# A change to a kernel

A Trainium2 kernel in Tile. Each change is traced through the code before it is run; then its result is given, and at the end why.

## The inputs

From the reference program:

~~~python
D_MODEL = 1024
BATCH = 1
SEQ = 2048
DEPTH = 1
CONV_CH = D_MODEL // 4
CONV_GROUPS = 4
CONV_WIDTH = 31
RET_VDIM = 64
RET_KDIM = RET_VDIM // 2
RET_HEADS = (3 * D_MODEL // 8) // RET_VDIM
RET_CHUNK = 128
ATT_HDIM = 64
ATT_HEADS = (3 * D_MODEL // 8) // ATT_HDIM
DILATED_BRANCHES = ((128, 1), (512, 4), (2048, 16))
ATT_BLOCK = 128
N_BUCKETS = 32
MAX_DISTANCE = 2048
D_FF = 4 * D_MODEL
EPS = 1e-6
ROPE_BASE = 10000.0
NEG_INF = -1e30
RET_W = RET_HEADS * RET_VDIM
ATT_W = ATT_HEADS * ATT_HDIM
MIX_W = CONV_CH + RET_W + ATT_W
IN_SIZES = (2 * CONV_CH, RET_HEADS * RET_KDIM, RET_HEADS * RET_KDIM, RET_W, RET_W, ATT_W, ATT_W, ATT_W)
IN_W = sum(IN_SIZES)
IN_SPLITS = [sum(IN_SIZES[:i + 1]) for i in range(len(IN_SIZES) - 1)]
kernel_name = "hybrid_conv_retention_dilated_attn"
F32 = jnp.float32
_drawn_inputs = setup_inputs
def setup_inputs(seed: int = 0) -> dict:
    key = jax.random.key(seed)
    ks = jax.random.split(key, 15)
    nrm = lambda k, shape: jax.random.normal(k, shape, F32)
    return {
        "x": nrm(ks[0], (BATCH, SEQ, D_MODEL)),
        "norm1_g": 1.0 + 0.02 * nrm(ks[1], (DEPTH, D_MODEL)),
        "w_in": nrm(ks[2], (DEPTH, D_MODEL, IN_W)) * D_MODEL ** -0.5,
        "conv_w": nrm(ks[3], (DEPTH, CONV_WIDTH, CONV_CH)) * CONV_WIDTH ** -0.5,
        "conv_b": 0.02 * nrm(ks[4], (DEPTH, CONV_CH)),
        "conv_g": 1.0 + 0.02 * nrm(ks[5], (DEPTH, CONV_CH)),
        "ret_g": 1.0 + 0.02 * nrm(ks[6], (DEPTH, RET_W)),
        "q_g": 1.0 + 0.02 * nrm(ks[7], (DEPTH, ATT_HDIM)),
        "k_g": 1.0 + 0.02 * nrm(ks[8], (DEPTH, ATT_HDIM)),
        "w_out": nrm(ks[9], (DEPTH, MIX_W, D_MODEL)) * MIX_W ** -0.5,
        "norm2_g": 1.0 + 0.02 * nrm(ks[10], (DEPTH, D_MODEL)),
        "w_ff1": nrm(ks[11], (DEPTH, D_MODEL, D_FF)) * D_MODEL ** -0.5,
        "w_ff2": nrm(ks[12], (DEPTH, D_FF, D_MODEL)) * D_FF ** -0.5,
        "rel_bias": 0.1 * nrm(ks[13], (N_BUCKETS, ATT_HEADS)),
    }
def setup_inputs(seed=0):
    import zlib
    import numpy as np
    out = dict(_drawn_inputs(seed))
    spreads = {}
    factors = {'norm1_g': 3.174,
     'conv_b': 19.315,
     'conv_g': 60.84,
     'ret_g': 7.328,
     'q_g': 8.0,
     'k_g': 8.0,
     'norm2_g': 10.65,
     'rel_bias': 23.417}
    for name, (base, spread) in spreads.items():
        noise = np.random.default_rng([zlib.crc32(name.encode()), seed]).standard_normal(out[name].shape)
        drawn = base * np.exp(spread * noise) if base else spread * noise
        out[name] = __import__('jax').numpy.asarray(drawn.astype(out[name].dtype))
    for name, factor in factors.items():
        out[name] = (out[name] * factor).astype(out[name].dtype)
    return out
~~~

## The kernel

This version passes the check below. Parts that the changes do not touch are left out, as marked.

~~~python
import math
from contextlib import ExitStack
import numpy as np
import concourse.bass as bass
from concourse import mybir
from concourse._compat import with_exitstack
F32 = mybir.dt.float32
F32R = mybir.dt.float32r
I32 = mybir.dt.int32
AF = mybir.ActivationFunctionType
ALU = mybir.AluOpType
AX = mybir.AxisListType
PSUM = bass.MemoryType.PSUM
DRAM = bass.MemoryType.DRAM
P = 128
D = 1024
KT = D // P
S = 2048
NT = S // P
FF = 4096
NF = FF // P
CONV = 256
TAPS = 31
HEADS = 6
W3 = 384
EPS = 1e-6
DILS = (1, 4, 16)
BIG = 1e30
TW = 384
HALF = 1024
GRP = 2
LEAD = 2
GAP = 2
WB = 8
LATER = 1000
CONV_A = (1, 0, 1, 0, 1)
CH = 512
@with_exitstack
def kernel_body(ctx, tc, x, xT, w_in, g1, g2, conv_w, conv_b, conv_g, ret_g, qk_g,
                             w_out, w_ff1, w_ff2, rel_bias, ident_c, bands_c, rope_c, decay_c,
                             causal_c, groups_c, outT):
    nc = tc.nc
    const = ctx.enter_context(tc.tile_pool(name="const", bufs=1))
    small = ctx.enter_context(tc.tile_pool(name="small", bufs=4))
    dram = ctx.enter_context(tc.tile_pool(name="dram", bufs=1, space=DRAM))
    qkT_d = [[dram.tile([P, 2, CH], F32, name=f"qkT_d{p}_{c}") for c in range(4)] for p in range(3)]
    v_d = dram.tile([S, W3], F32, name="v_d")
    o_d = [[dram.tile([S, 132], F32, name=f"o_d{b}_{p}") for p in range(3)] for b in range(3)]
    mix_d = [[dram.tile([P, HALF], F32, name=f"mix_d{k}_{h}") for h in range(2)] for k in range(KT)]
    band_d = dram.tile([HEADS * 3, P * TW], F32, name="band_d")
    def load_const(src, shape, name):
        t = const.tile(shape, F32, name=name)
        nc.sync.dma_start(out=t[:], in_=src)
        return t
    ident = load_const(ident_c, [P, P], "ident")
    ones = const.tile([P, 1], F32, name="ones")
    nc.vector.memset(ones[:], 1.0)
    g1t = load_const(g1, [P, KT], "g1t")
    g2t = load_const(g2, [P, KT], "g2t")
    rstd = const.tile([P, NT], F32, name="rstd")
    rhalf = const.tile([P, NT], F32, name="rhalf")
    power = const.tile([P, 1], F32, name="power")
    nc.vector.memset(power[:], -0.5)
    def rsqrt(y, x, n):
        nc.gpsimd.tensor_tensor(out=y, in0=x, in1=power[:].to_broadcast([P, n]), op=ALU.pow)
    def bc(ap, shape, axis):
        return ap.unsqueeze(axis).to_broadcast(shape)
    psA = ctx.enter_context(tc.tile_pool(name="psA", bufs=2, space=PSUM))
    consA = ctx.enter_context(tc.tile_pool(name="consA", bufs=1))
    stage = ctx.enter_context(tc.tile_pool(name="stage", bufs=3))
    proj = ExitStack()
    cv1 = proj.enter_context(tc.tile_pool(name="cv1", bufs=1))
    wp = proj.enter_context(tc.tile_pool(name="wp", bufs=48))
    hp = proj.enter_context(tc.tile_pool(name="hp", bufs=6))
    xp = proj.enter_context(tc.tile_pool(name="xp", bufs=2))
    first = ExitStack()
    rp = first.enter_context(tc.tile_pool(name="rp", bufs=2, side="right"))
    glu = ExitStack()
    cvw = glu.enter_context(tc.tile_pool(name="cvw", bufs=16, side="right"))
    cvp = glu.enter_context(tc.tile_pool(name="cvp", bufs=2, side="right"))
    def load_a(src, shape, name, pool=consA):
        t = pool.tile(shape, F32, name=name)
        nc.sync.dma_start(out=t[:], in_=src)
        return t
    def split_weights(c0, n, pool, tag):
        hi, lo = [], []
        for k0 in range(0, KT, 2):
            raw = stage.tile([P, 2, 512], F32, tag="raw", name=f"wraw{c0}_{k0}")
            nc.sync.dma_start(out=raw[:, :, :n],
                              in_=w_in[k0 * P:(k0 + 2) * P, c0:c0 + n].rearrange("(u p) c -> p u c", p=P))
            for u in range(2):
                k = k0 + u
                a = pool.tile([P, n], F32R, tag=tag, name=f"whi{c0}_{k}")
                b = pool.tile([P, n], F32R, tag=tag, name=f"wlo{c0}_{k}")
                nc.scalar.activation(out=a[:], in_=raw[:, u, :n], func=AF.Copy, scale=g1t[:, k:k + 1])
                nc.vector.scalar_tensor_tensor(out=b[:], in0=raw[:, u, :n], scalar=g1t[:, k:k + 1],
                                               in1=a[:].bitcast(F32), op0=ALU.mult, op1=ALU.subtract)
                hi.append(a)
                lo.append(b)
        return hi, lo
    xsrc = xT.rearrange("(k p) t -> p k t", p=P)
    def load_x(i):
        xs = xp.tile([P, KT, P], F32, tag="xs", name="xs")
        nc.sync.dma_start(out=xs[:], in_=xsrc[:, :, P * i:P * (i + 1)])
        return xs
    def load_xn(i):
        xn = cvp.tile([P, D], F32, tag="xn", name="xn", bufs=1)
        nc.sync.dma_start(out=xn[:], in_=x[i * P:(i + 1) * P, :])
        return xn
    def split_x(xs):
        hh = hp.tile([P, KT, P], F32R, tag="h", name="hh")
        hl = hp.tile([P, KT, P], F32R, tag="h", name="hl")
        nc.scalar.activation(out=hh[:], in_=xs[:], func=AF.Copy)
        nc.vector.tensor_tensor(out=hl[:], in0=xs[:], in1=hh[:].bitcast(F32), op=ALU.subtract)
        return hh, hl
    def gemm(ps, hs, ws):
        hh, hl = hs
        wh, wl = ws
        for k in range(KT):
            for m, (a, b) in enumerate(((hh, wh), (hh, wl), (hl, wh))):
                nc.tensor.matmul(ps, a[:, k, :], b[k][:], start=(k == 0 and m == 0), stop=(k == KT - 1 and m == 2))
    def bias_bands():
        rb = cv1.tile([33, HEADS], F32, name="rb")
        nc.vector.memset(rb[:], 1.0)
        nc.sync.dma_start(out=rb[0:32, :], in_=rel_bias)
        for b in range(3):
            bands = rp.tile([33, TW], F32, tag="rqk", name="bands")
            nc.sync.dma_start(out=bands[:], in_=bands_c[:, b, :])
            for h in range(HEADS):
                pb = psA.tile([P, 512], F32, tag="pt", name="pb")
                nc.tensor.matmul(pb[:, :TW], rb[:, h:h + 1].to_broadcast([33, P]), bands[:],
                                 start=True, stop=True)
                bt = rp.tile([P, TW], F32, tag="rtmp", name="bt")
# ... lines 134 to 137 left out
    def prefetch(i):
        hq[i] = split_x(x_first.pop(0) if x_first else load_x(i))
    w_conv = split_weights(0, 2 * CONV, cvw, "cw")
    xn_first = [load_xn(0)]
    x_first.append(load_x(1))
    xn_first.append(load_xn(1))
    w_ret = [split_weights(512 + g * W3, W3, wp, "w") for g in range(3)]
    bias_bands()
    cwt = load_a(conv_w, [P, 2, TAPS], "cwt", cv1)
    cbt = load_a(conv_b, [P, 2], "cbt", cv1)
    cgh = load_a(conv_g, [P, 2], "cgh", cv1)
    nc.vector.tensor_scalar(out=cgh[:], in0=cgh[:], scalar1=0.5, scalar2=None, op0=ALU.mult)
    grp = load_a(groups_c[:, 0:2], [P, 2], "grp", cv1)
    cbufs = []
# ... lines 152 to 159 left out
    st8 = consA.tile([P, 2, 64], F32, name="st8")
    nc.vector.memset(st8[:], 0.0)
    def conv_chunk(c):
        cbuf = cbufs[c]
        accs = [cv1.tile([P, CH], F32, tag=f"acc{j}", name=f"acc{j}")[:] for j in range(2)]
        for w in range(TAPS):
            for j in range(2):
                src = cbuf[:, j, w:w + CH]
                if w == 0:
                    nc.vector.tensor_scalar(out=accs[j], in0=src, scalar1=cwt[:, j, 0:1],
                                            scalar2=cbt[:, j:j + 1], op0=ALU.mult, op1=ALU.add)
                else:
                    nc.vector.scalar_tensor_tensor(out=accs[j], in0=src, scalar=cwt[:, j, w:w + 1],
                                                   in1=accs[j], op0=ALU.mult, op1=ALU.add)
            if w % 3 == 2:
                yield
        for _ in range(2):
            yield
        pm = psA.tile([P, 512], F32, tag="o", name="pm")
        for j in range(2):
            sq = cv1.tile([P, CH], F32, tag="tc", name="sqc")[:]
            nc.scalar.activation(out=sq, in_=accs[j], func=AF.Square)
            for q in range(4):
                nc.tensor.matmul(pm[:, (j * 4 + q) * 2:(j * 4 + q) * 2 + 2], sq[:, q * P:(q + 1) * P],
                                 grp[:], start=True, stop=True)
        ms = small.tile([P, 16], F32, tag="msc", name="msc", bufs=2)
        nc.vector.tensor_scalar(out=ms[:], in0=pm[:, 0:16], scalar1=EPS, scalar2=None, op0=ALU.add)
        rc = small.tile([P, 16], F32, tag="rc", name="rc", bufs=2)
        rsqrt(rc[:], ms[:], 16)
        for _ in range(2):
            yield
        for j in range(2):
            pr = psA.tile([P, 512], F32, tag="pt", name="pr")
            for q in range(4):
                for g in range(2):
                    cc = (j * 4 + q) * 2 + g
                    nc.tensor.matmul(pr[g * 64:(g + 1) * 64, q * P:(q + 1) * P],
                                     rc[:, cc:cc + 1].to_broadcast([P, 64]), ident[:],
                                     start=True, stop=True)
            hn = accs[j]
            nc.vector.scalar_tensor_tensor(out=hn, in0=accs[j], scalar=cgh[:, j:j + 1], in1=pr[:],
                                           op0=ALU.mult, op1=ALU.mult)
            th = cv1.tile([P, CH], F32, tag="tc", name="thc")[:]
# ... lines 203 to 205 left out
            nc.sync.dma_start(out=mix_d[j][c // 2][:, (c % 2) * CH:(c % 2 + 1) * CH], in_=th)
        yield
    def conv_part(i):
        hs = hq[i]
        xn = xn_first[i] if i < 2 else load_xn(i)
        ms = small.tile([P, 1], F32, tag="ms1", name="ms")
        nc.scalar.activation(out=xn[:], in_=xn[:], func=AF.Square, accum_out=ms[:])
        nc.vector.tensor_scalar(out=ms[:], in0=ms[:], scalar1=1.0 / D, scalar2=EPS, op0=ALU.mult, op1=ALU.add)
        rsqrt(rstd[:, i:i + 1], ms[:], 1)
        nc.vector.tensor_scalar(out=rhalf[:, i:i + 1], in0=rstd[:, i:i + 1], scalar1=0.5, scalar2=None,
                                op0=ALU.mult)
        ps = psA.tile([P, 512], F32, tag="mm", name="ps")
        gemm(ps[:], hs, w_conv)
        aa = cvp.tile([P, CONV], F32, tag="aa", name="aa")
        nc.scalar.activation(out=aa[:], in_=ps[:, 0:CONV], func=AF.Copy, scale=rhalf[:, i:i + 1])
        th = cvp.tile([P, CONV], F32, tag="th", name="th")
        nc.scalar.activation(out=th[:], in_=ps[:, CONV:2 * CONV], func=AF.Tanh, scale=rhalf[:, i:i + 1])
        nc.vector.scalar_tensor_tensor(out=aa[:], in0=th[:], scalar=1.0, in1=aa[:],
                                       op0=ALU.add, op1=ALU.mult)
        yield
        pt = psA.tile([P, 512], F32, tag="pt", name="ptc")
        for j in range(2):
            nc.tensor.transpose(pt[:, j * P:(j + 1) * P], aa[:, j * P:(j + 1) * P], ident[:])
        if i % 4 == 0:
            cbuf = cv1.tile([P, 2, TAPS - 1 + CH], F32, tag="cbuf", name="cbuf", bufs=2)
            if i == 0:
                nc.vector.memset(cbuf[:, :, 0:TAPS - 1], 0.0)
            else:
                nc.gpsimd.tensor_copy(out=cbuf[:, :, 0:TAPS - 1], in_=cbufs[-1][:, :, CH:CH + TAPS - 1])
            cbufs.append(cbuf)
        t0 = TAPS - 1 + (i % 4) * P
        nc.scalar.activation(out=cbufs[-1][:, :, t0:t0 + P],
                             in_=pt[:, 0:2 * P].rearrange("p (j t) -> p j t", j=2), func=AF.Copy)
        if i % 4 == 3:
            conv_work.append(conv_chunk(i // 4))
        yield
    def retain(i):
        hs = hq[i]
        rs = rstd[:, i:i + 1]
        rt = rp.tile([P, 2, 2, 32], F32, tag="rt", name="rt")
        nc.sync.dma_start(out=rt[:], in_=rope_c[i * P:(i + 1) * P])
        ps = psA.tile([P, 512], F32, tag="mm", name="ps")
        gemm(ps[:, :W3], hs, w_ret[0])
        raw = rp.tile([P, W3], F32, tag="raw", name="rraw", bufs=1)
        nc.scalar.activation(out=raw[:], in_=ps[:, :W3], func=AF.Copy, scale=rs)
        qk = rp.tile([P, W3], F32, tag="rqk", name="rqk")
        tmp = rp.tile([P, W3], F32, tag="rtmp", name="rtmp")
# ... lines 253 to 262 left out
        ps = psA.tile([P, 512], F32, tag="mm", name="ps")
        gemm(ps[:, :W3], hs, w_ret[1])
        vv = rp.tile([P, W3], F32, tag="rv", name="rv")
# ... lines 266 to 269 left out
        ps = psA.tile([P, 512], F32, tag="mm", name="ps")
        gemm(ps[:, :W3], hs, w_ret[2])
        sg = rp.tile([P, W3], F32, tag="rg", name="rg")
        th = rp.tile([P, W3], F32, tag="rtmp", name="rth")
# ... lines 274 to 278 left out
        pt = psA.tile([P, 512], F32, tag="pt", name="ptr")
# ... lines 280 to 282 left out
        kT = rp.tile([P, 2, P], F32, tag="rkT", name="rkT", bufs=1)
        nc.scalar.activation(out=kT[:, 0, :], in_=pt[:, P:2 * P], func=AF.Copy)
        nc.scalar.activation(out=kT[0:64, 1, :], in_=pt[0:64, 3 * P:4 * P], func=AF.Copy)
        qm = rp.tile([P, HEADS, P], F32, tag="rqm", name="rqm", bufs=1)
# ... lines 287 to 290 left out
        if i > 0:
            qT = rp.tile([P, 2, P], F32, tag="rqT", name="rqT", bufs=1)
# ... lines 293 to 295 left out
        sm = rp.tile([P, HEADS, P], F32, tag="rsm", name="rsm", bufs=1)
        for a, (h0, h1, n) in enumerate(((0, 4, P), (4, 6, 64))):
            sp = psA.tile([P, 512], F32, tag="s", name="rsp")
# ... lines 299 to 302 left out
        if i > 0:
            sd = rp.tile([P, HEADS, 64], F32, tag="rtmp", name="rsd")
# ... lines 305 to 309 left out
        po = psA.tile([P, 512], F32, tag="o", name="rpo")
# ... lines 311 to 316 left out
        if i < NT - 1:
            pk = psA.tile([P, 512], F32, tag="o", name="rpk")
# ... lines 319 to 323 left out
            for a in range(2):
# ... lines 325 to 327 left out
                nc.vector.tensor_scalar(out=st8[0:n, a, :], in0=st8[0:n, a, :], scalar1=decay[0:n, 3, a:a + 1],
                                        scalar2=None, op0=ALU.mult)
        sq = rp.tile([P, W3], F32, tag="rtmp", name="rsq")
        nc.scalar.activation(out=sq[:], in_=po[:, :W3], func=AF.Square)
        ss = small.tile([P, HEADS], F32, tag="rss", name="rss")
        nc.vector.tensor_reduce(out=ss[:], in_=sq[:].rearrange("p (h d) -> p h d", h=HEADS), axis=AX.X, op=ALU.add)
        nc.vector.tensor_tensor(out=ss[:], in0=ss[:], in1=decay[:, 2], op=ALU.mult)
        nc.vector.tensor_scalar(out=ss[:], in0=ss[:], scalar1=EPS, scalar2=None, op0=ALU.add)
        rr = small.tile([P, HEADS], F32, tag="rrr", name="rrr")
        rsqrt(rr[:], ss[:], HEADS)
        nc.vector.tensor_tensor(out=rr[:], in0=rr[:], in1=decay[:, 1], op=ALU.mult)
        ro = rp.tile([P, W3], F32, tag="ro", name="ro", bufs=1)
        nc.vector.tensor_tensor(out=ro[:].rearrange("p (h d) -> p h d", h=HEADS),
                                in0=po[:, :W3].rearrange("p (h d) -> p h d", h=HEADS),
                                in1=bc(rr[:], [P, HEADS, 64], 2), op=ALU.mult)
        nc.gpsimd.tensor_tensor(out=ro[:], in0=ro[:], in1=sg[:], op=ALU.mult)
        yield
        pt = psA.tile([P, 512], F32, tag="pt", name="ptr2")
        for p in range(3):
            nc.tensor.transpose(pt[:, p * P:(p + 1) * P], ro[:, p * P:(p + 1) * P], ident[:])
        rm = rp.tile([P, 3, P], F32, tag="rm", name="rm", bufs=1)
        nc.scalar.activation(out=rm[:], in_=pt[:, :W3].rearrange("p (a t) -> p a t", a=3), func=AF.Copy)
        t0 = (i % 8) * P
        for p in range(3):
            nc.sync.dma_start(out=mix_d[2 + p][i // 8][:, t0:t0 + P], in_=rm[:, p, :])
        yield
    conv_work = []
    def some_conv(n):
        at = tc.cur_priority
        tc.cur_priority = at + LATER
        while n and conv_work:
            if next(conv_work[0], "end") == "end":
                conv_work.pop(0)
            else:
                n -= 1
        tc.cur_priority = at
    conv_of = [conv_part(i) for i in range(NT)]
    ret_of = [retain(i) for i in range(NT)]
    def go(g, taps=0):
        next(g, None)
        some_conv(taps)
    prefetch(0)
# ... lines 370 to 398 left out
    def att_weights(g):
        w_att.append(split_weights(1664 + g * W3, W3, wp, "w"))
    prefetch(NT - 1)
    go(c1)
# ... lines 403 to 423 left out
    qkp = second.enter_context(tc.tile_pool(name="qkp", bufs=2, reuse_waits="tile"))
    def att_part(i):
        hs = hq[i]
        qk = []
        ss = small.tile([P, 2 * HEADS], F32, tag="ssq", name="ssq")
        for s in range(2):
            ps = psA.tile([P, 512], F32, tag="mm", name="ps")
            gemm(ps[:, :W3], hs, w_att[s])
            raw = qkp.tile([P, W3], F32, tag="raw", name="raw", bufs=4)
            nc.scalar.activation(out=raw[:], in_=ps[:, :W3], func=AF.Copy, scale=rstd[:, i:i + 1])
            sq = qkp.tile([P, W3], F32, tag="sqq", name="sqq")
            nc.scalar.activation(out=sq[:], in_=raw[:], func=AF.Square)
            nc.vector.tensor_reduce(out=ss[:, s * HEADS:(s + 1) * HEADS],
                                    in_=sq[:].rearrange("p (h d) -> p h d", h=HEADS), axis=AX.X, op=ALU.add)
            qk.append(raw)
            yield
        ms = small.tile([P, 12], F32, tag="ms12", name="ms12")
        nc.vector.tensor_scalar(out=ms[:], in0=ss[:], scalar1=1.0 / 64, scalar2=EPS,
                                op0=ALU.mult, op1=ALU.add)
        rq = small.tile([P, 12], F32, tag="rq", name="rq")
# ... lines 444 to 450 left out
        ps = psA.tile([P, 512], F32, tag="mm", name="ps")
        gemm(ps[:, :W3], hs, w_att[2])
        vt = qkp.tile([P, W3], F32, tag="vt", name="vt")
        nc.scalar.activation(out=vt[:], in_=ps[:, :W3], func=AF.Copy, scale=rstd[:, i:i + 1])
        nc.sync.dma_start(out=v_d[i * P:(i + 1) * P, :], in_=vt[:])
        yield
        for s in range(2):
            pt = psA.tile([P, 512], F32, tag="pt", name="ptq")
            for p in range(3):
                nc.tensor.transpose(pt[:, p * P:(p + 1) * P], qk[s][:, p * P:(p + 1) * P], ident[:])
            tt = qkp.tile([P, 3, P], F32, tag="tt", name="tt")
            nc.scalar.activation(out=tt[:], in_=pt[:, :W3].rearrange("p (a t) -> p a t", a=3), func=AF.Copy)
            for p in range(3):
                nc.sync.dma_start(out=qkT_d[p][i // 4][:, s, (i % 4) * P:(i % 4 + 1) * P], in_=tt[:, p, :])
        yield
    att_of = [att_part(i) for i in range(NT)]
    prefetch(0)
# ... lines 468 to 481 left out
    skp = stk.enter_context(tc.tile_pool(name="skp", bufs=1, side="right", reuse_waits="tile"))
    qs = [skp.tile([P, S], F32R, name=f"qs{h}") for h in range(2)]
    khi = [skp.tile([P, S], F32R, name=f"khi{h}") for h in range(2)]
    klo = [skp.tile([P, S], F32R, name=f"klo{h}") for h in range(2)]
    tabp = stk.enter_context(tc.tile_pool(name="tabp", bufs=1, side="right", reuse_waits="tile"))
    def band_table(p, b, full):
        w = 2 * P if full else P
        t = tabp.tile([P, 2, w], F32, tag=f"tab{b}", name="tab")
        for h in range(2):
            src = band_d[(2 * p + h) * 3 + b][127:127 + P * (TW - 1)].rearrange("(q w) -> q w", w=TW - 1)
            nc.sync.dma_start(out=t[:, h, :], in_=src[:, 2 * P - w:2 * P])
        return t
    def load_tables(p):
        return [band_table(p, b, b < 2) for b in range(3)]
    def build(p, c):
        cs = slice(c * CH, (c + 1) * CH)
        for h in range(2):
            raw = stage.tile([P, 2, CH], F32, tag="raw", name="qkraw")
            for u in range(2):
                nc.sync.dma_start(out=raw[u * 64:(u + 1) * 64], in_=qkT_d[p][c][h * 64:(h + 1) * 64])
            nc.scalar.activation(out=qs[h][:, cs], in_=raw[:, 0, :], func=AF.Copy)
            nc.scalar.activation(out=khi[h][:, cs], in_=raw[:, 1, :], func=AF.Copy)
            nc.gpsimd.tensor_tensor(out=qs[h][64:P, cs], in0=raw[64:P, 0, :], in1=qs[h][64:P, cs].bitcast(F32),
                                    op=ALU.subtract)
            nc.gpsimd.tensor_tensor(out=klo[h][:, cs], in0=raw[:, 1, :], in1=khi[h][:, cs].bitcast(F32),
                                    op=ALU.subtract)
# ... lines 508 to 524 left out
    lp = att.enter_context(tc.tile_pool(name="lp", bufs=4, side="right", reuse_waits="tile"))
    op = att.enter_context(tc.tile_pool(name="op", bufs=3, side="right", reuse_waits="tile"))
    cp = att.enter_context(tc.tile_pool(name="cp", bufs=2, side="right", reuse_waits="tile"))
    vp = att.enter_context(tc.tile_pool(name="vp", bufs=4, side="right", reuse_waits="tile"))
    actp = ctx.enter_context(tc.tile_pool(name="actp", bufs=16, reuse_waits="tile"))
    wcp = ctx.enter_context(tc.tile_pool(name="wcp", bufs=WB, reuse_waits="tile"))
    def split(src, pool, tag, shape):
        a = pool.tile(shape, F32R, tag=tag, name="hi_" + tag)
        b = pool.tile(shape, F32R, tag=tag, name="lo_" + tag)
        raw = stage.tile(shape, F32, tag="raw", name="rawc")
        nc.sync.dma_start(out=raw[:], in_=src)
        nc.scalar.activation(out=a[:], in_=raw[:], func=AF.Copy)
        nc.vector.tensor_tensor(out=b[:], in0=raw[:], in1=a[:].bitcast(F32), op=ALU.subtract)
        return a, b
    def load_mix(k, H):
        return split(mix_d[k][H][:], actp, "act", [P, HALF])
    def load_wout(d):
        return split(w_out[d], wcp, "w", [P, KT, P])
    turn = [0]
    def attend(tab, blocks, odst):
        orow = op.tile([P, 2, 132], F32, tag="orow", name="orow")
        w = tab.shape[2]
        one = all(len(v) == 1 for _, _, v in blocks)
        step = P if one else 256
        turn[0] += 1
        if one:
            sps = [psA.tile([P, 512], F32, tag=("s", "mm")[turn[0] % 2], name="sp")] * 2
            pts = [psA.tile([P, 512], F32, tag="pt", name="pt")] * 2
        else:
            sps = [psA.tile([P, 512], F32, tag=("s", "mm")[h], name="sp") for h in range(2)]
            pts = [psA.tile([P, 512], F32, tag="pt", name="pt") for _ in blocks]
        for h in range(2):
            sp = sps[h]
            o = h * 256 if one else 0
            for u, (qsl, ksl, vlist) in enumerate(blocks):
                c0, n = o + u * step, len(vlist) * P
                nc.tensor.matmul(sp[:, c0:c0 + n], qs[h][:, qsl], khi[h][:, ksl], start=True, stop=False)
                nc.tensor.matmul(sp[:, c0:c0 + n], qs[h][:, qsl], klo[h][:, ksl], start=False, stop=True)
        for h in range(2):
            sp = sps[h]
            o = h * 256 if one else 0
            for u, (qsl, ksl, vlist) in enumerate(blocks):
                nk = len(vlist)
                c0, n = o + u * step, nk * P
                lt = lp.tile([P, 256], F32, tag="lt", name="lt", bufs=8)
                nc.vector.tensor_tensor_reduce(out=lt[:, :n], in0=sp[:, c0:c0 + n], in1=tab[:, h, w - n:w],
                                               scale=1.0, scalar=3.0e38, op0=ALU.add, op1=ALU.min,
                                               accum_out=orow[:, u, 128 + h:129 + h])
                nc.scalar.activation(out=lt[:, :n], in_=lt[:, :n], func=AF.Exp, scale=-1.0,
                                     bias=orow[:, u, 128 + h:129 + h], accum_out=orow[:, u, 130 + h:131 + h])
                for c in range(nk):
                    q = (u * 2 + h) if one else h * nk + c
                    nc.tensor.transpose(pts[u][:, q * P:(q + 1) * P], lt[:, c * P:(c + 1) * P], ident[:])
        po = psA.tile([P, 512], F32, tag="o", name="po")
        for u, (qsl, ksl, vlist) in enumerate(blocks):
            nk = len(vlist)
            if u == 0 or not one:
                st = lp.tile([P, 512], F32, tag="st", name="st")
                n = 512 if one else 2 * nk * P
                if turn[0] % 2 == 0 if one else u == 0:
                    nc.scalar.activation(out=st[:, :n], in_=pts[u][:, :n], func=AF.Copy)
                else:
                    nc.vector.tensor_copy(out=st[:, :n], in_=pts[u][:, :n])
            for h in range(2):
                for c in range(nk):
                    q = (u * 2 + h) if one else h * nk + c
                    nc.tensor.matmul(po[:, u * P + h * 64:u * P + (h + 1) * 64], st[:, q * P:(q + 1) * P],
                                     vlist[c][:, h * 64:(h + 1) * 64], start=(c == 0), stop=(c == nk - 1))
        pv = po[:, 0:2 * P].rearrange("p (u c) -> p u c", u=2)
        if one:
            nc.vector.tensor_copy(out=orow[:, :, 0:P], in_=pv)
        else:
            nc.scalar.activation(out=orow[:, :, 0:P], in_=pv, func=AF.Copy)
        nc.sync.dma_start(out=odst, in_=orow[:])
    def combine(p, g):
        ot = cp.tile([P, 4, 3, 132], F32, tag="ot", name="ot", bufs=1)
        for b in range(3):
            nc.sync.dma_start(out=ot[:, :, b, :],
                              in_=o_d[b][p][g * CH:(g + 1) * CH, :].rearrange("(n k) c -> k n c", k=P))
        yield
        nm = ot[:, :, :, 128:130]
        mn = small.tile([P, 4, 2], F32, tag="mn", name="mn")
        nc.vector.tensor_reduce(out=mn[:], in_=nm.rearrange("p n b h -> p n h b"), axis=AX.X, op=ALU.min)
        e = small.tile([P, 4, 3, 2], F32, tag="e", name="e")
        for b in range(3):
            nc.vector.tensor_tensor(out=e[:, :, b, :], in0=mn[:], in1=nm[:, :, b, :], op=ALU.subtract)
        nc.scalar.activation(out=e[:], in_=e[:], func=AF.Exp)
        se = small.tile([P, 4, 3, 2], F32, tag="se", name="se")
        for b in range(3):
            nc.vector.tensor_tensor(out=se[:, :, b, :], in0=e[:, :, b, :], in1=ot[:, :, b, 130:132], op=ALU.mult)
        den = small.tile([P, 4, 2], F32, tag="den", name="den")
        nc.vector.tensor_reduce(out=den[:], in_=se[:].rearrange("p n b h -> p n h b"), axis=AX.X, op=ALU.add)
        nc.vector.reciprocal(out=den[:], in_=den[:])
        for b in range(3):
            nc.vector.tensor_tensor(out=e[:, :, b, :], in0=e[:, :, b, :], in1=den[:], op=ALU.mult)
        for n in range(4):
            ov = ot[:, n, :, 0:P].rearrange("p b (h d) -> p b h d", h=2)
            nc.vector.tensor_tensor(out=ov, in0=ov, in1=bc(e[:, n], [P, 3, 2, 64], 3), op=ALU.mult)
        mt = cp.tile([P, 4, P], F32, tag="mt", name="mt", bufs=1)
        nc.gpsimd.tensor_tensor(out=mt[:], in0=ot[:, :, 0, 0:P], in1=ot[:, :, 1, 0:P], op=ALU.add)
        nc.gpsimd.tensor_tensor(out=mt[:], in0=mt[:], in1=ot[:, :, 2, 0:P], op=ALU.add)
        yield
        pt = psA.tile([P, 512], F32, tag="o", name="ptm")
        for n in range(4):
            nc.tensor.transpose(pt[:, n * P:(n + 1) * P], mt[:, n, :], ident[:])
        mo = cp.tile([P, 512], F32, tag="mo", name="mo", bufs=1)
        nc.scalar.activation(out=mo[:], in_=pt[:], func=AF.Copy)
        nc.sync.dma_start(out=mix_d[5 + p][g // 2][:, (g % 2) * 512:(g % 2 + 1) * 512], in_=mo[:])
    todo = []
    def tick():
        for x in todo:
            x[0] -= 1
        due = [x for x in todo if x[0] <= 0]
        todo[:] = [x for x in todo if x[0] > 0]
        for x in due:
            x[1]()
    def add_combine(delay, p, g):
        c = combine(p, g)
        for n in range(3):
            todo.append([delay + n * GAP, lambda: next(c, None)])
    def attention(p):
        pc = slice(p * P, (p + 1) * P)
        tab1, tab4, tab16 = load_tables(p) if p else tabs
        v16 = v_d[:, pc].rearrange("(k r) c -> k r c", r=16)
        o16 = o_d[2][p].rearrange("(k r) c -> k r c", r=16)
        v4 = v_d[:, pc].rearrange("(m k r) c -> r k m c", k=P, r=4)
        o4 = o_d[1][p].rearrange("(m k r) c -> r k m c", k=P, r=4)
        v1 = v_d[:, pc].rearrange("(n k) c -> k n c", k=P)
        o1 = o_d[0][p].rearrange("(n k) c -> k n c", k=P)
        v16t = [None]
        def branch16(r0):
            if r0 % 4 == 0:
                v16t[0] = vp.tile([P, 4, P], F32, tag="v", name="v16")
                nc.sync.dma_start(out=v16t[0][:], in_=v16[:, r0:r0 + 4, :])
            blocks = []
            for r in (r0, r0 + 1):
                sl = slice(r, r + 16 * P - 15, 16)
                blocks.append((sl, sl, [v16t[0][:, r % 4, :]]))
            attend(tab16, blocks, o16[:, r0:r0 + 2, :])
        def branch4(half, r):
            m0 = 2 * half
            lo0 = max(m0 - 1, 0)
            vt = vp.tile([P, 4, P], F32, tag="v", name="v4")
            nc.sync.dma_start(out=vt[:, :m0 + 2 - lo0, :], in_=v4[r][:, lo0:m0 + 2, :])
            blocks = []
            for m in (m0, m0 + 1):
                lo = max(m - 1, 0)
                q0 = 512 * m + r
                blocks.append((slice(q0, q0 + 4 * P - 3, 4), slice(512 * lo + r, q0 + 4 * P - 3, 4),
                               [vt[:, mm - lo0, :] for mm in range(lo, m + 1)]))
            attend(tab4, blocks, o4[r][:, m0:m0 + 2, :])
        def branch1(n):
            n0 = max(n - 1, 0)
            vt = vp.tile([P, 4, P], F32, tag="v", name="v1")
            nc.sync.dma_start(out=vt[:, :n + 2 - n0, :], in_=v1[:, n0:n + 2, :])
            blocks = []
            for nn in (n, n + 1):
                lo = max(nn - 1, 0)
                blocks.append((slice(nn * P, (nn + 1) * P), slice(lo * P, (nn + 1) * P),
                               [vt[:, m - n0, :] for m in range(lo, nn + 1)]))
            attend(tab1, blocks, o1[:, n:n + 2, :])
        if p:
            todo.append([1, lambda: build(p, 2)])
            todo.append([4, lambda: build(p, 3)])
        else:
            build(0, 3)
        for r in range(4):
            branch4(0, r)
            tick()
        for n in range(0, 8, 2):
            branch1(n)
            tick()
        for r0 in range(0, 16, 2):
            branch16(r0)
            tick()
        add_combine(2, p, 0)
        add_combine(4, p, 1)
        if p < 2:
            todo.append([3, lambda: build(p + 1, 0)])
        for r in range(4):
            branch4(1, r)
            tick()
        for n in range(8, 16, 2):
            branch1(n)
            if p < 2 and n == 10:
                build(p + 1, 1)
            if n == 10:
                add_combine(2, p, 2)
            tick()
        add_combine(2, p, 3)
    mix0, wout0 = [], []
    def ahead(k, d):
        at = tc.cur_priority
        tc.cur_priority = at + LATER
        if k is not None:
            mix0.append(load_mix(k, 0))
        if d is not None:
            wout0.append(load_wout(d))
        tc.cur_priority = at
    for p in range(3):
        if p == 2:
            for k in range(7):
                todo.append([8 + 2 * k, lambda k=k: ahead(k, None)])
            todo.append([21, lambda: ahead(None, 0)])
            todo.append([23, lambda: ahead(None, 1)])
            todo.append([25, lambda: ahead(7, 2)])
        attention(p)
    while todo:
        tick()
    att.close()
    stk.close()
    x1p = ctx.enter_context(tc.tile_pool(name="x1p", bufs=8, side="right", reuse_waits="tile"))
    tp = ctx.enter_context(tc.tile_pool(name="tp", bufs=2, side="right", reuse_waits="tile"))
    hidp = ctx.enter_context(tc.tile_pool(name="hidp", bufs=8, side="right", reuse_waits="tile"))
    wxp = ctx.enter_context(tc.tile_pool(name="wxp", bufs=2, side="right", reuse_waits="tile"))
    turn = [0]
    def bank(name):
        turn[0] += 1
        return psA.tile([P, CH], F32, tag=("mm", "s", "pt", "o")[turn[0] % 4], name=name)
    def mm3(ps, w, wsel, act, csel, first, last):
        for m, (a, b) in enumerate(((0, 0), (0, 1), (1, 0))):
            nc.tensor.matmul(ps, w[a][wsel], act[b][csel], start=(first and m == 0), stop=(last and m == 2))
    for H in range(2):
        mix = mix0 if H == 0 else [load_mix(k, H) for k in range(KT)]
        x1, h2 = [], []
        ssum = [tp.tile([P, CH], F32, tag="ssum", name=f"ssum{c}") for c in range(2)]
        for d in range(KT):
            wo = wout0[d] if H == 0 and d < len(wout0) else load_wout(d)
            xt = x1p.tile([P, HALF], F32, tag="x1", name=f"x1_{d}")
            nc.sync.dma_start(out=xt[:], in_=xT[d * P:(d + 1) * P, H * HALF:(H + 1) * HALF])
            for c in range(2):
                cs = slice(c * CH, (c + 1) * CH)
                ps = bank("psc")
                for k in range(KT):
                    mm3(ps[:], wo, (slice(None), k, slice(None)), mix[k], (slice(None), cs), k == 0, k == KT - 1)
                nc.vector.tensor_tensor(out=xt[:, cs], in0=xt[:, cs], in1=ps[:], op=ALU.add)
                if d == 0:
                    nc.scalar.activation(out=ssum[c][:], in_=xt[:, cs], func=AF.Square)
                else:
                    sq = tp.tile([P, CH], F32, tag="sq", name="sq2")
                    nc.scalar.activation(out=sq[:], in_=xt[:, cs], func=AF.Square)
                    nc.gpsimd.tensor_tensor(out=ssum[c][:], in0=ssum[c][:], in1=sq[:], op=ALU.add)
            x1.append(xt)
        for k in range(KT):
            hh = actp.tile([P, HALF], F32R, tag="act", name=f"h2h{k}")
            hl = actp.tile([P, HALF], F32R, tag="act", name=f"h2l{k}")
            nc.scalar.activation(out=hh[:], in_=x1[k][:], func=AF.Copy, scale=g2t[:, k:k + 1])
            nc.vector.scalar_tensor_tensor(out=hl[:], in0=x1[k][:], scalar=g2t[:, k:k + 1],
                                           in1=hh[:].bitcast(F32), op0=ALU.mult, op1=ALU.subtract)
            h2.append((hh, hl))
        rb = tp.tile([P, HALF], F32, tag="rb", name="rb", bufs=1)
        for c in range(2):
            pm = bank("pm2")
            for q in range(4):
                nc.tensor.matmul(pm[:, q:q + 1], ssum[c][:, q * P:(q + 1) * P], ones[:], start=True, stop=True)
            ms = small.tile([P, 4], F32, tag="ms4", name="ms4")
            nc.vector.tensor_scalar(out=ms[:], in0=pm[:, 0:4], scalar1=1.0 / D, scalar2=EPS,
                                    op0=ALU.mult, op1=ALU.add)
            r2 = small.tile([P, 4], F32, tag="r2", name="r2")
            rsqrt(r2[:], ms[:], 4)
            pr = bank("pr2")
            for q in range(4):
                nc.tensor.matmul(pr[:, q * P:(q + 1) * P], r2[:, q:q + 1].to_broadcast([P, P]), ident[:],
                                 start=True, stop=True)
            nc.scalar.activation(out=rb[:, c * CH:(c + 1) * CH], in_=pr[:], func=AF.Copy)
        def ff1(g):
            hid, w2 = [], []
            for f in range(g * GRP, (g + 1) * GRP):
                w1 = split(w_ff1[f], wxp if f % GRP == 0 else wcp, "w", [P, KT, P])
                hh = hidp.tile([P, HALF], F32R, tag="hid", name="hidh")
                hl = hidp.tile([P, HALF], F32R, tag="hid", name="hidl")
                for c in range(2):
                    cs = slice(c * CH, (c + 1) * CH)
                    ps = bank("psf")
                    for k in range(KT):
                        mm3(ps[:], w1, (slice(None), k, slice(None)), h2[k], (slice(None), cs), k == 0, k == KT - 1)
                    r = tp.tile([P, CH], F32, tag="r", name="r")
                    nc.vector.scalar_tensor_tensor(out=r[:], in0=ps[:], scalar=0.0, in1=rb[:, cs],
# ... lines 803 to 805 left out
                    nc.vector.tensor_tensor(out=hl[:, cs], in0=r[:], in1=hh[:, cs].bitcast(F32), op=ALU.subtract)
                hid.append((hh, hl))
                w2.append(split(w_ff2[f * P:(f + 1) * P, :], wcp, "w", [P, D]))
            return hid, w2
        def ff2(g, hid, w2):
            for d in range(KT):
                for c in range(2):
                    cs = slice(c * CH, (c + 1) * CH)
                    ps = bank("pso")
                    for u in range(GRP):
                        mm3(ps[:], w2[u], (slice(None), slice(d * P, (d + 1) * P)), hid[u], (slice(None), cs),
                            u == 0, u == GRP - 1)
                    nc.vector.tensor_tensor(out=x1[d][:, cs], in0=x1[d][:, cs], in1=ps[:], op=ALU.add)
                if g == NF // GRP - 1:
                    nc.sync.dma_start(out=outT[d * P:(d + 1) * P, H * HALF:(H + 1) * HALF], in_=x1[d][:])
        ahead = ff1(0)
        for g in range(NF // GRP):
            cur = ahead
            if g + 1 < NF // GRP:
                ahead = ff1(g + 1)
            ff2(g, *cur)
def _shape_constants():
    ident = np.eye(P, dtype=np.float32)
    bands = np.zeros((33, 3, TW), np.float32)
    c = np.arange(TW)
    dist = 255 - c
    valid = (dist >= 0) & (dist <= P)
    for b, dil in enumerate(DILS):
        n = np.clip(dist, 0, P) * dil
        nf = np.maximum(n, 1).astype(np.float32)
# ... lines 836 to 840 left out
    inv = (1.0 / (np.float32(10000.0) ** np.linspace(0, 1, 16, dtype=np.float32))).astype(np.float32)
    ang = (np.arange(S, dtype=np.float32)[:, None] * inv[None, :]).astype(np.float64)
    cos, sin = np.repeat(np.cos(ang), 2, axis=1), np.repeat(np.sin(ang), 2, axis=1)
    sin[:, 0::2] *= -1.0
    ks = 32.0 ** -0.5
    rope = np.stack([np.stack([cos, cos * ks], 1), np.stack([sin, sin * ks], 1)], 1).astype(np.float32)
    lg = np.log(1.0 - 2.0 ** (-5.0 - np.arange(HEADS)))
    j = np.arange(P)[:, None] + 1.0
    decay = np.zeros((P, 4, HEADS), np.float32)
    decay[:, 0] = np.exp(-lg * j)
# ... lines 851 to 860 left out
    groups[64:, 1] = 1.0 / 64
    return ident, bands, rope, decay, causal, groups
def _layout(x, norm1_g, w_in, conv_w, conv_b, conv_g, ret_g, q_g, k_g, w_out, norm2_g, w_ff1, w_ff2, rel_bias):
    a = {}
# ... lines 865 to 871 left out
    a["conv_g"] = conv_g[0].reshape(2, P).T
    a["ret_g"] = np.broadcast_to(ret_g[0][None], (P, W3))
    a["qk_g"] = np.broadcast_to(np.stack([q_g[0], k_g[0]])[:, None], (2, P, 64))
    a["w_out"] = w_out[0].reshape(KT, P, KT, P).transpose(2, 1, 0, 3)
    a["w_ff1"] = w_ff1[0].reshape(KT, P, NF, P).transpose(2, 1, 0, 3)
    a["w_ff2"] = w_ff2[0]
    a["rel_bias"] = rel_bias
    for name, v in zip(("ident_c", "bands_c", "rope_c", "decay_c", "causal_c", "groups_c"), _shape_constants()):
        a[name] = v
    return {k: np.ascontiguousarray(v) for k, v in a.items()}
def kernel(**inputs):
    import concourse.bacc as bacc
# ... lines 884 to 887 left out
    args = [nc.dram_tensor(n, v.shape, mybir.dt.from_np(v.dtype), kind="ExternalInput").ap()
            for n, v in arrays.items()]
    out = nc.dram_tensor("outT", (D, S), F32, kind="ExternalOutput").ap()
    with tile.TileContext(nc, schedule_with_timeline_sim=True) as tc:
        kernel_body(tc, *args, out)
    r = run_bass_kernel_spmd(nc, [arrays], core_ids=[0])
    return np.ascontiguousarray(r.results[0]["outT"].T)[None]
~~~

## The check

Each version is built for the chip and then run in the instruction-level simulator with its race detector on. The run must end, and the outputs must be finite and agree with the reference within bounds. A version can fail by a data race, a semaphore race, a deadlock, NaN or inf, wrong values, a read of memory that it has not written, or a refusal by the build. The simulator fills memory that was never written with NaN and refuses most reads of bytes that still belong to an earlier tile. Tile gives a tile its slot at its first write; tiles of one tag take their slots in the order in which the code first writes them, while other ready work may be reordered; a deadlock over slots is found when the kernel is built.

## Change 1, to the kernel above

~~~diff
--- before.py
+++ after.py
@@ -31,6 +31,7 @@
 GRP = 2
 LEAD = 2
 GAP = 2
+AHEAD = 2
 WB = 8
 LATER = 1000
 CONV_A = (1, 0, 1, 0, 1)
@@ -547,12 +548,12 @@
         one = all(len(v) == 1 for _, _, v in blocks)
         step = P if one else 256
         turn[0] += 1
+        par = turn[0] % 2
+        lts = {}
         if one:
-            sps = [psA.tile([P, 512], F32, tag=("s", "mm")[turn[0] % 2], name="sp")] * 2
-            pts = [psA.tile([P, 512], F32, tag="pt", name="pt")] * 2
+            sps = [psA.tile([P, 512], F32, tag=("s", "mm")[par], name="sp")] * 2
         else:
             sps = [psA.tile([P, 512], F32, tag=("s", "mm")[h], name="sp") for h in range(2)]
-            pts = [psA.tile([P, 512], F32, tag="pt", name="pt") for _ in blocks]
         for h in range(2):
             sp = sps[h]
             o = h * 256 if one else 0
@@ -572,23 +573,37 @@
                                                accum_out=orow[:, u, 128 + h:129 + h])
                 nc.scalar.activation(out=lt[:, :n], in_=lt[:, :n], func=AF.Exp, scale=-1.0,
                                      bias=orow[:, u, 128 + h:129 + h], accum_out=orow[:, u, 130 + h:131 + h])
+                lts[h, u] = lt
+        yield
+        if one:
+            pts = [psA.tile([P, 512], F32, tag="pt", name="pt")] * 2
+        else:
+            pts = [psA.tile([P, 512], F32, tag="pt", name="pt") for _ in blocks]
+        for u, (qsl, ksl, vlist) in enumerate(blocks):
+            nk = len(vlist)
+            for h in range(2):
                 for c in range(nk):
                     q = (u * 2 + h) if one else h * nk + c
-                    nc.tensor.transpose(pts[u][:, q * P:(q + 1) * P], lt[:, c * P:(c + 1) * P], ident[:])
-        po = psA.tile([P, 512], F32, tag="o", name="po")
+                    nc.tensor.transpose(pts[u][:, q * P:(q + 1) * P], lts[h, u][:, c * P:(c + 1) * P], ident[:])
+        sts = []
         for u, (qsl, ksl, vlist) in enumerate(blocks):
             nk = len(vlist)
             if u == 0 or not one:
                 st = lp.tile([P, 512], F32, tag="st", name="st")
                 n = 512 if one else 2 * nk * P
-                if turn[0] % 2 == 0 if one else u == 0:
+                if par if one else u == 0:
                     nc.scalar.activation(out=st[:, :n], in_=pts[u][:, :n], func=AF.Copy)
                 else:
                     nc.vector.tensor_copy(out=st[:, :n], in_=pts[u][:, :n])
+            sts.append(st)
+        yield
+        po = psA.tile([P, 512], F32, tag="o", name="po")
+        for u, (qsl, ksl, vlist) in enumerate(blocks):
+            nk = len(vlist)
             for h in range(2):
                 for c in range(nk):
                     q = (u * 2 + h) if one else h * nk + c
-                    nc.tensor.matmul(po[:, u * P + h * 64:u * P + (h + 1) * 64], st[:, q * P:(q + 1) * P],
+                    nc.tensor.matmul(po[:, u * P + h * 64:u * P + (h + 1) * 64], sts[u][:, q * P:(q + 1) * P],
                                      vlist[c][:, h * 64:(h + 1) * 64], start=(c == 0), stop=(c == nk - 1))
         pv = po[:, 0:2 * P].rearrange("p (u c) -> p u c", u=2)
         if one:
@@ -596,6 +611,7 @@
         else:
             nc.scalar.activation(out=orow[:, :, 0:P], in_=pv, func=AF.Copy)
         nc.sync.dma_start(out=odst, in_=orow[:])
+        yield
     def combine(p, g):
         ot = cp.tile([P, 4, 3, 132], F32, tag="ot", name="ot", bufs=1)
         for b in range(3):
@@ -641,7 +657,17 @@
     def add_combine(delay, p, g):
         c = combine(p, g)
         for n in range(3):
-            todo.append([delay + n * GAP, lambda: next(c, None)])
+            todo.append([delay + AHEAD + n * GAP, lambda: next(c, None)])
+    flight = []
+    def unit(u):
+        head = flight.pop(0) if u is None or len(flight) == AHEAD else None
+        if head:
+            next(head)
+        if u:
+            next(u)
+            flight.append(u)
+        if head:
+            next(head)
     def attention(p):
         pc = slice(p * P, (p + 1) * P)
         tab1, tab4, tab16 = load_tables(p) if p else tabs
@@ -660,7 +686,7 @@
             for r in (r0, r0 + 1):
                 sl = slice(r, r + 16 * P - 15, 16)
                 blocks.append((sl, sl, [v16t[0][:, r % 4, :]]))
-            attend(tab16, blocks, o16[:, r0:r0 + 2, :])
+            return attend(tab16, blocks, o16[:, r0:r0 + 2, :])
         def branch4(half, r):
             m0 = 2 * half
             lo0 = max(m0 - 1, 0)
@@ -672,7 +698,7 @@
                 q0 = 512 * m + r
                 blocks.append((slice(q0, q0 + 4 * P - 3, 4), slice(512 * lo + r, q0 + 4 * P - 3, 4),
                                [vt[:, mm - lo0, :] for mm in range(lo, m + 1)]))
-            attend(tab4, blocks, o4[r][:, m0:m0 + 2, :])
+            return attend(tab4, blocks, o4[r][:, m0:m0 + 2, :])
         def branch1(n):
             n0 = max(n - 1, 0)
             vt = vp.tile([P, 4, P], F32, tag="v", name="v1")
@@ -682,30 +708,30 @@
                 lo = max(nn - 1, 0)
                 blocks.append((slice(nn * P, (nn + 1) * P), slice(lo * P, (nn + 1) * P),
                                [vt[:, m - n0, :] for m in range(lo, nn + 1)]))
-            attend(tab1, blocks, o1[:, n:n + 2, :])
+            return attend(tab1, blocks, o1[:, n:n + 2, :])
         if p:
             todo.append([1, lambda: build(p, 2)])
             todo.append([4, lambda: build(p, 3)])
         else:
             build(0, 3)
         for r in range(4):
-            branch4(0, r)
+            unit(branch4(0, r))
             tick()
         for n in range(0, 8, 2):
-            branch1(n)
+            unit(branch1(n))
             tick()
         for r0 in range(0, 16, 2):
-            branch16(r0)
+            unit(branch16(r0))
             tick()
         add_combine(2, p, 0)
         add_combine(4, p, 1)
         if p < 2:
             todo.append([3, lambda: build(p + 1, 0)])
         for r in range(4):
-            branch4(1, r)
+            unit(branch4(1, r))
             tick()
         for n in range(8, 16, 2):
-            branch1(n)
+            unit(branch1(n))
             if p < 2 and n == 10:
                 build(p + 1, 1)
             if n == 10:
@@ -729,6 +755,10 @@
             todo.append([23, lambda: ahead(None, 1)])
             todo.append([25, lambda: ahead(7, 2)])
         attention(p)
+    while flight or todo:
+        if flight:
+            unit(None)
+        tick()
     while todo:
         tick()
     att.close()
~~~

### Trace

1. The diff in order.
   - `AHEAD = 2` is a new constant.
   - `attend`: `par` and `lts` are new, and the "pt" PSUM tiles move later.
   - A first `yield` follows the exps. The transposes then read `lts[h, u]` in u, h order.
   - `sts` collects the copies, then a second `yield`. "o" is allocated after it, and a third `yield` follows the store to `odst`.
   - `add_combine`: each delay grows by `AHEAD`.
   - `unit` and `flight` are new.
   - The branches return the generator, and the calls go through `unit`.
   - A drain loop runs after `attention(p)` over all p.

2. How does `unit` order the stages? With units numbered 0, 1, 2: `unit(0)` and `unit(1)` run only stage 1, because `len(flight)` is 0 and then 1. `unit(2)` pops 0, runs stage 2 of 0, stage 1 of 2, then stage 3 of 0. Unit n therefore stores its output inside the call for n+2. At the end `unit(None)` runs stages 2 and 3 of one head. Each generator takes exactly three `next` calls and has three yields, so no StopIteration escapes.

3. Do the SBUF slots carry two units in flight?
   - "lt" has `bufs=8`, four per unit. Units 0 and 1 hold 8. The transposes of 0 are coded before stage 1 of 2 writes a ninth, so the releasing reads come first.
   - "orow" has 3: units 0, 1 and 2 are live together. Unit 3 comes after stage 3 of unit 0.
   - "v" has 4: the branch call loads the tile of n+2 while n and n+1 are unread, which makes three. Branch 16 uses one tile per two units, so fewer.
   - "st" has 4: one or two per head, consumed by stage 3 of that same head.

   No circular wait over slots comes out of these counts.

4. PSUM: tags "mm", "s", "pt" and "o" with two buffers each make eight banks, as before. "s" and "mm" are finished inside stage 1, "pt" inside stage 2, "o" inside stage 3. In a `one` unit the four transposes share a bank at q = 0, 2, 1, 3 under the new loop order, each writing its own 128 columns. The Trainium skill's PSUM page says `first_mm` clears bits, not data, so finished transposes stay intact. In `po` each (u, h) group runs its c = 0 and c = 1 matmuls consecutively, so no open group loses its bits.

5. Indices: branch4(0, r) has block lengths 1 and 2, so `one` is false. u = 0 fills q 0..1 with n = 256, and u = 1 fills q 0..3 with n = 512. `sts[u]` is read at the same q. For `one`, the single `st` is appended twice. `par` swaps which engine copies; ScalarE and VectorE may both read PSUM. `lts` holds all four keys before the first yield.

6. Could `build` overwrite `qs`, `khi` or `klo` under a deferred unit? Only stage 1 reads those and the tables, and stage 1 runs inside the same call position where `attend` stood. Relative order with builds and `load_tables` is unchanged.

7. Do the combines see every store? Take T as ticks after the last branch16 of a p.
   - At T = 0 flight holds r0 = 12 and 14. These are stored at the calls before T = 1 and T = 2.
   - Combine 0 has delays 4, 6, 8.
   - Combine 1, from `add_combine(4, p, 1)`, has 6, 8, 10.
   - Combine 2 is added before T = 6 and fires at 9, 11, 13. It needs branch1(8) and (10), retired before T = 7 and T = 8.
   - Combine 3 fires at 12, 14, 16. It needs units 12 and 14, retired before T = 9 and T = 10.

   Each store of `o_d` is coded before its read. "ot" and "mt" with one buffer: combine 0 stage 2 precedes combine 1 stage 1 at T = 6 in `todo` order, and combine 0 stage 3 precedes combine 1 stage 2 at T = 8. Both hold.

8. Who reads what the combines write? Stage 3 writes `mix_d[5 + p][g // 2][:, (g % 2) * 512:(g % 2 + 1) * 512]`. For p = 2, combines 0 and 1 fill `mix_d[7][0]`, columns 0..511 and 512..1023. The reader is `todo.append([25, lambda: ahead(7, 2)])`, which calls `load_mix(7, 0)` on all of `mix_d[7][0]`. That 25 is not changed by the diff.

9. Count from the start of attention(2). Branch4 half 0 gives 4 ticks, branch1 4, branch16 8: T = 0 is tick 16.
   - Before the change combine 1 had delays 4, 6, 8, so stage 3 ran at tick 24 and the load at 25 came after.
   - Now combine 0 stage 3 is at 16 + 8 = 24, and combine 1 stage 3 is at 16 + 4 + 2 + 4 = 26.
   - Attention(2) ends at tick 24. The first drain trip runs `unit(None)` and tick 25, which fires `ahead(7, 2)`. The second drain trip, at tick 26, writes columns 512..1023.

   The load is coded before the only write of those columns.

10. Can the scheduler mend that? Dependencies are taken from code order, so the load waits for combine 0's write, while combine 1's write becomes a write after a read and must wait for the load. `at + LATER` changes priority, not the recorded dependency. No earlier line writes `mix_d[7][0]` columns 512..1023, since each `mix_d` tile has its own name.

11. The other early loads: `mix_d[5][0]` and `mix_d[6][0]` load at ticks 18 and 20. p = 1's combine 1 ends at T = 10, which is tick 2 of attention(2), so these are safe. Conv and retention rows come from earlier phases. Half 1 loads come after the drain.

12. What is read: 128 x 512 fp32 of DRAM scratch never written, hence NaN fill. `split` DMAs it to `raw`, ScalarE copies it to the hi tile, and VectorE forms NaN minus NaN in lo. Every `wout` matmul with k = 7 over columns 512..1023 for H = 0 takes it, then `xt`, `ssum` and `outT`.

13. Weighing: slots, banks and `o_d` order close. One fault remains and holds on every schedule: tick 25 against tick 26 on `mix_d[7][0]`. Nothing printed makes the build refuse the partial read. The forecast is NaN met on the way from unwritten scratch; reporting it as a read of unwritten memory is the nearest alternative.

Verdict before the run: it produces NaN or inf (chance of passing: 4 in 100).

### Result

The version produced NaN or inf.

~~~text
NonfiniteError: mix_d7_0_99 has 65536 nan elements, 50%
~~~

## Trying a fix

Steps 8 to 10 hold: `mix_d7_0_99` is `mix_d[7][0]`, and 65536 elements, 50%, are its 128 x 512 columns from combine 1, written at tick 26 and loaded at 25. The load must come after 26; moving it by `AHEAD` gives 27 and keeps the deferred units.

~~~diff
--- before.py
+++ after.py
@@ -754,5 +754,5 @@
             todo.append([21, lambda: ahead(None, 0)])
             todo.append([23, lambda: ahead(None, 1)])
-            todo.append([25, lambda: ahead(7, 2)])
+            todo.append([25 + AHEAD, lambda: ahead(7, 2)])
         attention(p)
     while flight or todo:
~~~

Combine 1 writes the second half at tick 26, and the load follows at 27. The drain loop still runs there, since combines 2 and 3 last to ticks 29 and 32. The earlier mix loads read rows finished by tick 2 of attention(2). The 16 "act" tiles and six of the eight "w" slots stay as counted. Some risk remains of a fault in the new unit order that the NaN hid. Chance of passing: 93 in 100.

The patched version passed the check.

The pass confirms that moving the load past combine 1's last write removes the NaN; the patched version was not run on a chip. The patch cures the fault and leaves the change whole. It gives up two ticks of lead in code order, for `load_wout(2)` as well, which did not need to move. Calling `ahead(7, 2)` after the drain loop would serve too, with less lead.

## Why change 1 failed

Dependencies follow the traced order, so a write coded later cannot feed a load, and `LATER` only changes priority. The rule comes from the code and the way Tile records dependencies. Before the change combine 1 ended at tick 24, so the load's fixed count was late enough.

A chip would be harmed too: the load would take whatever that DRAM scratch held, giving wrong numbers (not run).

The trace in hindsight. The forecast was right, and steps 8 to 10 decided it. One side step is false. Step 4 says "q = 0, 2, 1, 3 under the new loop order"; the new code loops u outside h, so `u * 2 + h` gives 0, 1, 2, 3, and 0, 2, 1, 3 was the old order. The conclusion there is unaffected, since the columns are disjoint. The result settles step 13's doubt about how unwritten scratch is reported: as NaN, named on the DRAM tile itself, so the onward path in step 12 to `outT` is not shown by the failing run. The patched version passes with only the load's tick changed, which bears out the tick count.

To carry over. When a change lengthens the delay of work queued on a tick counter, recount every hard-coded delay of a consumer of that work, and compare its tick with that of the last write to each part it reads.
